# A change to a kernel

A Trainium2 kernel in raw Bass. Each change is traced through the code before it is run; then its result is given, and at the end why.

## The inputs

From the reference program:

~~~python
D_MODEL = 2048
BATCH = 1
SEQ = 256
DEPTH = 1
N_META = 16
CONV_CH = D_MODEL
CONV_WIDTH = 31
GLA_HEADS = 4
GLA_DK = D_MODEL // 2 // GLA_HEADS
GLA_DV = D_MODEL // GLA_HEADS
GLA_GATE_RANK = 16
GLA_TAU = 16.0
GLA_CHUNK = 64
PEER_HEADS = 8
PEER_NKEYS = 128
PEER_N = PEER_NKEYS * PEER_NKEYS
PEER_DK = 256
PEER_TOPK = 16
PEER_TOKEN_BLOCK = 128
EPS = 1e-6
COL_CONV = 2 * CONV_CH
COL_Q = GLA_HEADS * GLA_DK
COL_K = GLA_HEADS * GLA_DK
COL_V = GLA_HEADS * GLA_DV
COL_R = GLA_HEADS * GLA_DV
COL_A = GLA_GATE_RANK
COL_MERGE = 2 * D_MODEL
COL_TOTAL = COL_CONV + COL_Q + COL_K + COL_V + COL_R + COL_A + COL_MERGE
N_MEM = 256
N_MIXERS = 2
EXPAND = 2
INNER = EXPAND * D_MODEL
XA_HEADS = 4
XA_WIDTH = INNER // 4
XA_DIM = XA_WIDTH // XA_HEADS
MIX_WIDTH = INNER - XA_WIDTH
DN_HEAD_DIM = 128
DN_V_HEADS = MIX_WIDTH // DN_HEAD_DIM
DN_QK_HEADS = DN_V_HEADS // 2
DN_QK_WIDTH = DN_QK_HEADS * DN_HEAD_DIM
DN_CONV = 4
DN_CHUNK = 64
SB_HEAD_DIM = 128
SB_BLOCK = 128
def setup_inputs(seed=0):
    out = dict(first_inputs(seed))
    for name, value in second_inputs(seed + 1).items():
        if name != "x":
            out[name + "_2"] = value
    return out
def setup_inputs(seed=0):
    import zlib
    import numpy as np
    out = dict(_drawn_inputs(seed))
    spreads = {}
    factors = {'conv_ln_g': 2.966,
     'conv_ln_b': 3.087,
     'gla_norm_g': 3.449,
     'norm_g_2': 3.802,
     'mem_norm_g_2': 8.0,
     'xa_q_norm_g_2': 8.0,
     'xa_k_norm_g_2': 8.0,
     'dn_out_norm_g_2': 6.136}
    for name, (base, spread) in spreads.items():
        noise = np.random.default_rng([zlib.crc32(name.encode()), seed]).standard_normal(out[name].shape)
        drawn = base * np.exp(spread * noise) if base else spread * noise
        out[name] = __import__('jax').numpy.asarray(drawn.astype(out[name].dtype))
    for name, factor in factors.items():
        out[name] = (out[name] * factor).astype(out[name].dtype)
    return out
~~~

## The kernel

This version passes the check below. Parts that the changes do not touch are left out, as marked.

~~~python
import itertools
import math
from contextlib import ExitStack, contextmanager
import concourse.bass as bass
from concourse import mybir
F32 = mybir.dt.float32
U32 = mybir.dt.uint32
ALU = mybir.AluOpType
ACT = mybir.ActivationFunctionType
AX = mybir.AxisListType
ds = bass.ds
P = 128
D = 2048
# ... lines 14 to 17 left out
MT = TX // P
# ... lines 19 to 38 left out
PH, NKEY, PTOP = 8, 128, 16
CD = 1280
DH = 128
# ... lines 42 to 61 left out
def build(nc, a, out):
# ... lines 63 to 82 left out
    with outer:
# ... lines 84 to 89 left out
        iota = tensor("iota", [P, NKEY])
# ... lines 91 to 93 left out
        keyi = tensor("keyi", [P, 2, PTOP], U32)
        posi = tensor("posi", [P, 3, PTOP], U32)
        idx = tensor("idx", [P, MT * PH, PTOP], U32)
# ... lines 97 to 106 left out
        def load_panels(sp, source, turns, g0, first=1):
            if turns > first:
                with sp.Fori(first, turns) as i:
# ... lines 110 to 126 left out
        first = [x for j in range(KT) for x in (("a", j), ("b", j))]
        first += [("k", t) for t in range(NT)] + [("q", t) for t in range(NT)]
        first += [("v", t) for t in range(KT)] + [("r", t) for t in range(KT)]
        first += [x for t in range(KT) for x in (("m", t), ("y", t))]
        first += [x for t in range(KT) for x in (("g", t), ("o", t))]
        NF = len(first)
# ... lines 133 to 167 left out
        with phase() as c:
# ... lines 169 to 181 left out
            with nc.Block() as block:
# ... lines 183 to 202 left out
                def _(pool):
# ... lines 204 to 206 left out
                    nc.gpsimd.affine_select(out=ident[:, :], in_=ones[:, :], compare_op=ALU.is_equal, fill=0.0,
                                            base=0, pattern=[[-1, P]], channel_multiplier=1).then_inc(id_done, 1)
                    nc.gpsimd.iota(iota[:, :], [[1, NKEY]], base=0, channel_multiplier=0,
# ... lines 210 to 232 left out
                def _(pe):
                    at = [0]
                    def bank_free(n):
                        kind, t = first[n]
# ... lines 237 to 256 left out
                    def stream(upto):
                        for n in range(at[0], upto):
                            kind, t = first[n]
# ... lines 260 to 425 left out
                def _(act):
                    at = [2 * KT]
                    def evict_to(upto):
                        for n in range(at[0], upto):
                            kind, t = first[n]
# ... lines 431 to 452 left out
                    def fade(x, src, by):
                        nc.scalar.activation(x, src, ACT.Exp, scale=1.0 / GTAU).then_inc(by, 1)
# ... lines 455 to 461 left out
                    def o_norm(n):
# ... lines 463 to 468 left out
                        nc.scalar.activation(rsn[:, 0, :], ssn, ACT.Sqrt, bias=eps_c[:, :], scale=1.0 / GDV).then_inc(o_roots, 1)
                    def o_evict(n):
                        act.wait_ge(o_inv, n + 1)
                        for h in range(GH):
                            nc.scalar.activation(o_tok[:, h, :], PS[:, h, :], ACT.Copy, scale=rsn[:, 1, h:h + 1]).then_inc(o_out, 1)
# ... lines 474 to 480 left out
                    for m, rows in enumerate((P, P, NM)):
                        nc.scalar.activation(ss[0:rows, 1, m:m + 1], ss[0:rows, 0, m:m + 1], ACT.Sqrt,
                                             bias=eps_c[0:rows, :], scale=1.0 / D).then_inc(rt_done, 1)
                    act.wait_ge(par_in, 16)
                    for k in range(1, KT, 2):
                        act.wait_ge(tr, k + 1)
                        nc.scalar.activation(xT[:, k, :], PS[:, norm_bank(k), 0:T], ACT.Copy,
                                             scale=pcol("norm1_g", k)).then_inc(ev_act, 1)
# ... lines 489 to 495 left out
                    for half in range(2):
                        evict_to(34 + 2 * half)
                        tb, col, _ = PAR["b_alpha"]
                        for t in range(4 * half, 4 * half + 4):
                            act.wait_ge(z_ready, t + 1)
                            nc.scalar.activation(bT[:, t, :], PS[:, t % 4, 0:T], ACT.Identity,
                                                 bias=par[:, tb, col + t:col + t + 1]).then_inc(z_out, 1)
                    act.wait_ge(z_out, NT)
                    nc.scalar.activation(ls, bT, ACT.Abs).then_inc(lg, 1)
                    act.wait_ge(lg, 1)
                    nc.scalar.activation(ls, ls, ACT.Exp, scale=-1.0).then_inc(lg, 1)
                    act.wait_ge(lg, 2)
                    nc.scalar.activation(ls, ls, ACT.Ln, bias=1.0).then_inc(lg, 1)
# ... lines 509 to 522 left out
                    nc.scalar.activation(rstd, PS[:, 1, 0:TX], ACT.Sqrt, bias=eps_c[:, :], scale=1.0 / D).then_inc(root, 1)
                    evict_to(54)
                    act.wait_ge(normed, 1)
                    for k in range(KT):
                        nc.scalar.activation(conv_y[:, k, :], conv_y[:, k, :], ACT.Silu, bias=pcol("conv_ln_b", k),
                                             scale=pcol("conv_ln_g", k)).then_inc(conv_act, 1)
# ... lines 529 to 555 left out
                def _(dve):
                    at = [0]
                    def evict_to(upto):
                        for n in range(at[0], upto):
                            kind, t = first[n]
# ... lines 561 to 642 left out
                    nc.vector.tensor_tensor_reduce(out=S[:, 0:4, :].rearrange("p t n -> p (t n)"), in0=xtok[:, 1, :], in1=xtok[:, 1, :],
                                                   scale=1.0, scalar=0.0, op0=ALU.mult, op1=ALU.add,
# ... lines 645 to 663 left out
                    done = 0
                    tb, col, _ = PAR["conv_b"]
                    for g in range(KT // 2):
                        dve.wait_ge(glu, 2 * g + 2)
                        for tap in range(CONV_W):
                            for j in (2 * g, 2 * g + 1):
# ... lines 670 to 674 left out
                                else:
                                    dve.wait_ge(taps_done, done - 1)
# ... lines 677 to 679 left out
                                done += 1
# ... lines 681 to 737 left out
        HN, US, GS, VS, OS = MT * PH, 4, 4, 4, 4
        CG = D - CD
        h_tok = spot(0, MT, D)
        xn_tok = spot(4096, MT, D)
        xnT = spot(8192, KT, TX)
        W0 = ring[:, :, :, :].rearrange("p s k n -> p (s k n)").rearrange("p (i t) -> p i t", t=P)
        W1 = spot(4096, NKEY, P)
        weights_of = (W0, W1)
        Ug = spot(12544, US, D)
        mem_tok, kraw, grow = spot(16640, MT, D), spot(20736, 2 * PH, P), spot(33536, D)
        keyT, memT = spot(31488, 2 * PH, P), spot(27392, KT, TX)
        scores = (spot(33536, PH, 2 * NKEY), spot(25344, PH, 2 * NKEY))
        q2T = spot(22272, 2, 2, TX)
        first, second = spot(22272, OS, NKEY), spot(22272 + OS * NKEY, OS, NKEY)
        Vg = spot(23296, GS, CG)
        Vd = spot(23296 + GS * CG, VS, CD)
        assert 23296 + GS * CG + VS * CD <= 31488
        kx, vx = spot(31488, XH * XD // P, TX), spot(33536, MT, XH * XD)
        frow, junk, y_tok, xn2 = spot(4096, D), spot(8192, D), spot(12544, MT, D), spot(16640, MT, D)
        hT, x1 = xnT, h_tok
        _o = [20736]
        def piece(*shape):
            _o[0] += math.prod(shape)
            return spot(_o[0] - math.prod(shape), *shape)
        keys, wall, turned = piece(MT, 2, P), piece(MT, P), piece(3, P)
        ex, den, rden = piece(HN, PTOP), piece(HN), piece(HN)
        dots, gel, negmax = piece(2, PTOP), piece(PTOP), piece(HN)
        assert _o[0] <= 22272
        _o[0] = 23296
        sw2, cand, cand2 = piece(2, NKEY), piece(PTOP * PTOP), piece(PTOP * PTOP)
        val, idxf, posf, best = piece(2, PTOP), piece(2, PTOP), piece(2, PTOP), piece(HN, PTOP)
        hot, ssp, ssm = piece(2, PTOP, PTOP), piece(MT, 8), piece(2, MT)
        rs2, ssf = piece(2, MT), piece(6, MT)
        assert _o[0] <= 25344
        LOWEST = -3.0e38
        LINKS = 20
        WS = 5
        wts = ring[:, :, :, :].rearrange("p s k n -> p (s k n)")[:, 0:WS * KT * P].rearrange("p (s k n) -> p s k n", k=KT, n=P)
        wt_in = [sem(f"wt_in{s}") for s in range(WS)]
        ab_in = sem("wab_in")
# ... lines 778 to 795 stand in the diff
            vg_in = [sem(f"vg_in{s}") for s in range(GS)]
            vd_in = [sem(f"vd_in{s}") for s in range(VS)]
            with nc.Block() as block:
                @block.sync
                def _(sp):
                    for m in range(MT):
                        sp.dma_start(mem_tok[:, m, :], a["mem_2"][0, m * P:(m + 1) * P, :]).then_inc(m_in, 16)
                    load_panels(sp, wout_panel, 2, G_WO)
                    load_panels(sp, wq_panel, 2, G_WQ, 0)
                    load_turn(sp, kvk_panel, 0, G_KK)
                    load_turn(sp, kvv_panel, 0, G_KV)
                    sp.wait_ge(found, HN)
                    sp.wait_ge(tile_ready, KV_END)
                    for i in range(NKEY):
                        if i >= VS:
                            sp.wait_ge(vd_used, i - VS + 1)
                        sp.dma_start(Vd[:, i % VS, :], a["peer_vd"][i * P:(i + 1) * P, :]).then_inc(vd_in[i % VS], 16)
                        if i == 80:
                            sp.wait_ge(vd_used, 32)
                            sp.dma_start(frow, a["normf_g"].unsqueeze(0).broadcast_to([P, D])).then_inc(f_in, 16)
                            sp.dma_start(wab, a["dn_ab"]).then_inc(ab_in, 16)
                    for s in range(WS):
                        sp.wait_ge(vd_used, min(16 * (s + 1), NKEY - 1))
                        sp.dma_start(wts[:, s, :, :], a["dn_tiles"][48 + s]).then_inc(wt_in[s], 16)
                @block.gpsimd
                def _(pool):
                    for m in range(MT):
                        nc.gpsimd.dma_start(h_tok[:, m, :], a["x"][0, m * P:(m + 1) * P, :]).then_inc(x_in, 16)
                    for n, name in enumerate(("peer_k1", "peer_k2")):
                        nc.gpsimd.dma_start(kraw[:, n * PH:(n + 1) * PH, :],
                                            a[name][0].rearrange("h n d -> n h d")).then_inc(k_in, 16)
                    nc.gpsimd.dma_start(grow, a["norm2_g"][0:1, :].broadcast_to([P, D])).then_inc(g_in, 16)
                    for n in range(HN):
                        pool.wait_ge(found, n + 1)
                        for j in range(PTOP):
                            at = n * PTOP + j
                            if at >= US:
                                pool.wait_ge(u_used, at - US + 1)
                                pool.sem_inc(pool_step, 1)
# ... lines 835 to 844 stand in the diff
                            nc.gpsimd.indirect_dma_start(
                                Vg[:, at % GS, :], None, a["peer_vg"],
                                bass.IndirectOffsetOnAxis(ap=idx[:, n, j:j + 1], axis=0)).then_inc(vg_in[at % GS], 16)
                    pool.wait_ge(x_in, 32)
                    pool.wait_ge(k_in, 32)
                    pool.wait_ge(g_in, 16)
                @block.tensor
                def _(pe):
                    def h_transposes(p):
                        pe.wait_ge(h_added, 2 * p + 2)
                        if p == 0:
                            pe.wait_ge(kt_out, 1)
                        elif p >= 2:
                            pe.wait_ge(ht_out, 2 * p - 2)
                        for k in range(2):
                            for m in range(MT):
                                last = nc.tensor.transpose(PS[:, 4 + p % 2, k * TX + m * P:k * TX + (m + 1) * P],
                                                           h_tok[:, m, p * PW + k * P:p * PW + (k + 1) * P], ident[:, :])
                        last.then_inc(ht_done, 1)
                    def mem_transposes(n):
                        pe.wait_ge(m_scaled, MT)
                        if n == 0:
                            pe.wait_ge(kt_out, 1)
                        elif n >= 2:
                            pe.wait_ge(mt_out, 2 * n - 2)
                        for k in range(2):
                            for m in range(MT):
                                last = nc.tensor.transpose(PS[:, 6 + n % 2, k * TX + m * P:k * TX + (m + 1) * P],
                                                           mem_tok[:, m, (2 * n + k) * P:(2 * n + k + 1) * P], ident[:, :])
                        last.then_inc(mt_done, 1)
                    for p in range(2 * RING):
                        s = p % RING
                        pe.wait_ge(slot_loaded[s], 16 * (G_WO // RING + 1 + p // RING))
                        for m in range(MT):
                            n = MT * p + m
                            if n >= 4:
                                pe.wait_ge(h_added, n - 3)
# ... lines 882 to 885 left out
                        if p == 0:
                            pe.wait_ge(k_in, 32)
                            for n in range(2 * PH):
# ... lines 889 to 896 left out
                    def score_products(h):
# ... lines 898 to 903 left out
                        for m in range(MT):
                            for side in range(2):
                                last = nc.tensor.matmul(PS[:, 4 + h % 2, (2 * m + side) * NKEY:(2 * m + side + 1) * NKEY],
                                                        q2T[:, h % 2, side, m * P:(m + 1) * P], keyT[:, side * PH + h, :],
                                                        start=True, stop=True)
                        last.then_inc(sc_done, 1)
                    for h in range(PH):
# ... lines 911 to 929 left out
                    score_products(PH - 1)
                    pe.wait_ge(mt_out, KT)
                    for s in range(RING):
                        pe.wait_ge(slot_loaded[s], 16 * (G_KK // RING + 1))
                        for h in range(TPP):
                            t = s * TPP + h
                            if t < 4:
                                pe.wait_ge(q_out, 2 * PH - 3 + t)
                            else:
                                pe.wait_ge(kk_taken, t - 3)
# ... lines 940 to 943 left out
                    for s in range(RING):
                        pe.wait_ge(slot_loaded[s], 16 * (G_KV // RING + 1))
                        for m in range(MT):
                            t = s * MT + m
                            if t < 4:
                                pe.wait_ge(kk_taken, TPI - 3 + t)
                            else:
                                pe.wait_ge(kv_taken, t - 3)
                            for k in range(KT):
                                last = nc.tensor.matmul(PS[:, t % 4, 0:PW], memT[:, k, m * P:(m + 1) * P], ring[:, s, k, :],
                                                        start=(k == 0), stop=(k == KT - 1))
                            last.then_inc(tile_ready, 1)
                    def pick_transposes(m):
                        pe.wait_ge(found, PH * (m + 1))
                        if m == 0:
                            pe.wait_ge(sc_out, 2 * PH)
                        else:
                            pe.wait_ge(it_out, m)
                        for side in range(2):
                            nc.tensor.transpose(PS[:, 5, side * P:(side + 1) * P], keys[:, m, side, :], ident[:, :])
                        pe.wait_ge(w_ready, PH * (m + 1))
                        nc.tensor.transpose(PS[:, 5, 2 * P:3 * P], wall[:, m, :], ident[:, :]).then_inc(it_done, 1)
                    def dense(i, m):
                        pe.wait_ge(vd_in[i % VS], 16 * (i // VS + 1))
                        if i == 0:
                            pe.wait_ge(w_out, NKEY // 4 * (m + 1))
                            if m == 0:
                                pe.wait_ge(kv_taken, TPI)
                                pe.wait_ge(sc_out, 2 * PH)
                        for at in range(0, CD, BANK):
                            w = min(BANK, CD - at)
                            to = PS[:, 2 * m + at // BANK, :] if w == BANK else PS[:, 4 + m, 0:w]
                            last = nc.tensor.matmul(to, weights_of[m][:, i, :], Vd[:, i % VS, at:at + w],
                                                    start=(i == 0), stop=(i == NKEY - 1))
                        return last
                    for m in range(MT):
                        pick_transposes(m)
                        for t in range(P):
# ... lines 982 to 988 stand in the diff
                            if m and t % 32 == 31:
                                dense(t // 32, 0)
                    for i in range(NKEY):
                        if i >= VS:
                            dense(i, 0)
                        last = dense(i, 1)
                        if i < NKEY - 1:
                            last.then_inc(vd_used, 1)
                        else:
                            last.then_inc(y_dense, 1)
                    for m in range(MT):
                        pe.wait_ge(xn2_ready, m + 1)
                        if m == 0:
                            pe.wait_ge(y_added, 2 * MT)
                        for k in range(KT):
                            last = nc.tensor.transpose(PS[:, k // 2, (k % 2) * TX + m * P:(k % 2) * TX + (m + 1) * P],
                                                       xn2[:, m, k * P:(k + 1) * P], ident[:, :])
                            if m and k % 2:
                                last.then_inc(nt_done, 1)
                @block.scalar
                def _(act):
                    def h_evict(p):
                        act.wait_ge(ht_done, p + 1)
                        for k in range(2):
                            nc.scalar.activation(xnT[:, 2 * p + k, :], PS[:, 4 + p % 2, k * TX:(k + 1) * TX], ACT.Copy,
                                                 scale=pcol("norm2_g", 2 * p + k)).then_inc(ht_out, 1)
                    def h_square(p):
                        for m in range(MT):
                            act.wait_ge(h_added, 2 * p + m + 1)
                            nc.scalar.activation(xn_tok[:, m, p * PW:(p + 1) * PW], h_tok[:, m, p * PW:(p + 1) * PW], ACT.Square,
                                                 accum_out=ssp[:, m, p:p + 1]).then_inc(h_squares, 1)
                    def mem_evict(n):
                        act.wait_ge(mt_done, n + 1)
                        for k in range(2):
                            nc.scalar.activation(memT[:, 2 * n + k, :], PS[:, 6 + n % 2, k * TX:(k + 1) * TX], ACT.Copy,
                                                 scale=pcol("mem_norm_g_2", 2 * n + k)).then_inc(mt_out, 1)
                    for p in range(2 * RING):
                        if p == 1:
# ... lines 1027 to 1033 left out
                            nc.scalar.activation(ssm[:, 1, :], ssm[:, 0, :], ACT.Sqrt, bias=eps_c[:, :], scale=1.0 / D).then_inc(m_roots, 1)
                        if p == 2:
                            act.wait_ge(m_scale, 1)
                            for m in range(MT):
                                nc.scalar.activation(mem_tok[:, m, :], mem_tok[:, m, :], ACT.Copy,
                                                     scale=ssm[:, 0, m:m + 1]).then_inc(m_scaled, 1)
                        if p:
                            h_evict(p - 1)
                            if p >= 4:
                                mem_evict(2 * (p - 4))
                                mem_evict(2 * (p - 4) + 1)
                        if p < 2 * RING - 1:
                            h_square(p)
                    h_evict(2 * RING - 1)
                    h_square(2 * RING - 1)
                    act.wait_ge(h_sum, 1)
                    nc.scalar.activation(rs2[:, 1, :], rs2[:, 0, :], ACT.Sqrt, bias=eps_c[:, :], scale=1.0 / D).then_inc(h_roots, 1)
                    def score_evict(h):
                        act.wait_ge(sc_done, h + 1)
                        if h == 0:
                            act.wait_ge(h_scale, 1)
                            act.wait_ge(xn_done, MT)
                        for m in range(MT):
                            nc.scalar.activation(scores[m][:, h, :], PS[:, 4 + h % 2, m * 2 * NKEY:(m + 1) * 2 * NKEY], ACT.Copy,
                                                 scale=rs2[:, 0, m:m + 1]).then_inc(sc_out, 1)
                    def gates(n):
                        act.wait_ge(max_ready, n + 1)
                        nc.scalar.activation(ex[:, n, :], best[:, n, :], ACT.Exp, bias=negmax[:, n:n + 1],
                                             accum_out=den[:, n:n + 1]).then_inc(exp_ready, 1)
                    def gelu(n):
                        act.wait_ge(u_used, PTOP * (n + 1))
                        if n:
                            act.wait_ge(w_ready, n)
                        nc.scalar.activation(gel, dots[:, n % 2, :], ACT.Gelu).then_inc(gelu_ready, 1)
                    def w_evict(g):
                        m, t = divmod(4 * g, P)
                        act.wait_ge(oh_used, 4 * g + 4)
                        nc.scalar.activation(weights_of[m][:, :, t:t + 4].rearrange("p i t -> p t i"),
                                             PS[:, 6 + g % 2, :].rearrange("p (t i) -> p t i", i=NKEY), ACT.Copy).then_inc(w_out, 1)
# ... lines 1073 to 1080 stand in the diff
                            if h >= 2:
                                act.wait_ge(sc_done, h - 1)
                            nc.scalar.activation(q2T[:, h % 2, side, :], PS[:, (2 * h + side) % 4, 0:TX], ACT.Copy).then_inc(q_out, 1)
                            if h and side == 0:
                                score_evict(h - 1)
                        if h in (4, 6):
                            gates(h // 2 - 2)
                    score_evict(PH - 1)
                    done = 2
                    for n in range(HN):
                        for later in beside.get(n, ()):
                            gates(later)
                            done += 1
                        if n in (2, 3):
                            for t in range(4 * (n - 2), 4 * (n - 1)):
                                act.wait_ge(tile_ready, TPI + TPP * G_KK + t + 1)
                                nc.scalar.activation(kx[:, t, :], PS[:, t % 4, 0:TX], ACT.Copy).then_inc(kk_taken, 1)
                        if n in (4, 5):
                            for t in range(4 * (n - 4), 4 * (n - 3)):
                                act.wait_ge(tile_ready, TPI + TPP * G_KV + t + 1)
# ... lines 1101 to 1115 stand in the diff
                    for m in range(MT):
                        act.wait_ge(y_added, 2 * m + 2)
                        if m:
                            act.wait_ge(f_squares, 2)
                        total(0, h_tok, m)
                        act.wait_ge(f_squares, 2 * m + 1)
                        nc.scalar.activation(ssf[:, 2, m:m + 1], ssf[:, 0, m:m + 1], ACT.Sqrt, bias=eps_c[:, :], scale=1.0 / D).then_inc(f_roots, 1)
                        act.wait_ge(y_ready, m + 1)
                        total(1, y_tok, m)
                        act.wait_ge(f_chain, 3 * m + 2)
                        nc.scalar.activation(ssf[:, 4, m:m + 1], ssf[:, 1, m:m + 1], ACT.Sqrt, bias=eps_c[:, :], scale=1.0 / D).then_inc(f_roots, 1)
                    for k in range(1, KT, 4):
                        act.wait_ge(nt_done, k // 2 + 1)
                        for j in (k - 1, k):
                            nc.scalar.activation(hT[:, j, :], PS[:, j // 2, (j % 2) * TX:(j % 2 + 1) * TX], ACT.Copy,
                                                 scale=pcol("norm_g_2", j)).then_inc(nt_out, 1)
                @block.vector
                def _(dve):
                    dve.wait_ge(x_in, 32)
                    for p in range(2 * RING):
                        if p == 2:
                            dve.wait_ge(m_roots, 1)
                            nc.vector.reciprocal(ssm[:, 0, :], ssm[:, 1, :]).then_inc(m_scale, 1)
                        for m in range(MT):
                            dve.wait_ge(tile_ready, TPI + TPP * G_WO + MT * p + m + 1)
                            hc = h_tok[:, m, p * PW:(p + 1) * PW]
                            nc.vector.tensor_tensor(hc, hc, PS[:, (MT * p + m) % 4, 0:PW], ALU.add).then_inc(h_added, 1)
                    dve.wait_ge(h_squares, 4 * RING)
                    nc.vector.tensor_reduce(rs2[:, 0, :], ssp, axis=AX.X, op=ALU.add).then_inc(h_sum, 1)
                    dve.wait_ge(h_roots, 1)
                    nc.vector.reciprocal(rs2[:, 0, :], rs2[:, 1, :]).then_inc(h_scale, 1)
                    dve.wait_ge(h_scale, 1)
                    dve.wait_ge(g_in, 16)
                    for m in range(MT):
                        nc.vector.scalar_tensor_tensor(xn_tok[:, m, :], h_tok[:, m, :], rs2[:, 0, m:m + 1], grow,
                                                       ALU.mult, ALU.mult).then_inc(xn_done, 1)
                    def search(n):
                        m, h = divmod(n, PH)
# ... lines 1154 to 1177 left out
                            yield from top16(val[:, side, :], keyi[:, side, :], src[:, side, :], sw2[:, side, :])
                        dve.wait_ge(chain, at[0])
                        then(nc.vector.tensor_copy(idxf, keyi[:, :, :]))
                        then(nc.vector.tensor_tensor(cand.rearrange("p (a b) -> p a b", b=PTOP),
                                                     val[:, 0, :].unsqueeze(2).broadcast_to([P, PTOP, PTOP]),
                                                     val[:, 1, :].unsqueeze(1).broadcast_to([P, PTOP, PTOP]), ALU.add))
                        yield
                        dve.wait_ge(chain, at[0])
                        yield from top16(best[:, n, :], posi[:, 0, :], cand, cand2)
                        dve.wait_ge(chain, at[0])
                        nc.vector.tensor_scalar(negmax[:, n:n + 1], best[:, n, 0:1], -1.0, None, ALU.mult).then_inc(max_ready, 1)
                        then(nc.vector.tensor_scalar(posi[:, 1, :], posi[:, 0, :], 4, None, ALU.logical_shift_right))
                        then(nc.vector.tensor_scalar(posi[:, 2, :], posi[:, 0, :], PTOP - 1, None, ALU.bitwise_and))
                        yield
                        dve.wait_ge(chain, at[0])
                        then(nc.vector.tensor_copy(posf, posi[:, 1:3, :]))
                        dve.wait_ge(chain, at[0])
                        then(nc.vector.tensor_tensor(hot, posf.unsqueeze(3).broadcast_to([P, 2, PTOP, PTOP]),
                                                     iota[:, 0:PTOP].unsqueeze(1).unsqueeze(1).broadcast_to([P, 2, PTOP, PTOP]),
                                                     ALU.is_equal))
                        yield
                        dve.wait_ge(chain, at[0])
                        then(nc.vector.tensor_tensor(hot, hot, idxf.unsqueeze(2).broadcast_to([P, 2, PTOP, PTOP]), ALU.mult))
                        yield
                        dve.wait_ge(chain, at[0])
                        picked = keys[:, m, :, h * PTOP:(h + 1) * PTOP]
                        then(nc.vector.tensor_reduce(picked, hot, axis=AX.X, op=ALU.add))
                        yield
                        dve.wait_ge(chain, at[0])
                        nc.vector.scalar_tensor_tensor(idx[:, n, :], picked[:, 0, :], float(NKEY), picked[:, 1, :],
                                                       ALU.mult, ALU.add).then_inc(found, 1)
                        assert at[0] == LINKS * (n + 1), at
                    def weights(n):
                        m, h = divmod(n, PH)
                        dve.wait_ge(exp_ready, n + 1)
                        nc.vector.reciprocal(rden[:, n:n + 1], den[:, n:n + 1]).then_inc(den_ready, 1)
                        dve.wait_ge(den_ready, n + 1)
# ... lines 1215 to 1229 stand in the diff
                    for n in range(HN):
                        runs = beside.get(n, ())
                        steps = itertools.chain.from_iterable(search(later) for later in runs)
                        for j in range(PTOP):
                            at = n * PTOP + j
                            dve.wait_ge(u_in[at % US], 16 * (at // US + 1))
                            nc.vector.tensor_tensor_reduce(out=Ug[:, at % US, :], in0=Ug[:, at % US, :],
                                                           in1=xn_tok[:, n // PH, :], scale=1.0, scalar=0.0, op0=ALU.mult,
                                                           op1=ALU.add, accum_out=dots[:, n % 2, j:j + 1]).then_inc(u_used, 1)
                            if j == 2 and n:
# ... lines 1240 to 1253 stand in the diff
                            at = n * PTOP + j
                            hc = h_tok[:, m, CD:D]
                            dve.wait_ge(vg_in[at % GS], 16 * (at // GS + 1))
                            if at:
                                dve.wait_ge(vg_used, at)
                            nc.vector.scalar_tensor_tensor(hc, Vg[:, at % GS, :], wall[:, m, h * PTOP + j:h * PTOP + j + 1], hc,
                                                           ALU.mult, ALU.add).then_inc(vg_used, 1)
                    dve.wait_ge(y_dense, 1)
                    dve.wait_ge(f_in, 16)
                    def add_dense(m):
                        hc = h_tok[:, m, 0:2 * BANK]
                        nc.vector.tensor_tensor(hc, hc, PS[:, 2 * m:2 * m + 2, :].rearrange("p b n -> p (b n)"),
                                                ALU.add).then_inc(y_added, 1)
                        hc, w = h_tok[:, m, 2 * BANK:CD], CD - 2 * BANK
                        nc.vector.tensor_tensor(hc, hc, PS[:, 4 + m, 0:w], ALU.add).then_inc(y_added, 1)
                        dve.wait_ge(y_added, 2 * m + 2)
                    def scaled(m):
                        nc.vector.tensor_tensor(y_tok[:, m, :], h_tok[:, m, :], frow, ALU.mult).then_inc(y_ready, 1)
                    def row_sums(m):
                        dve.wait_ge(f_roots, 2 * m + 1)
                        nc.vector.reciprocal(ssf[:, 3, m:m + 1], ssf[:, 2, m:m + 1]).then_inc(f_chain, 1)
                        dve.wait_ge(f_chain, 3 * m + 1)
                        dve.wait_ge(f_squares, 2 * m + 2)
                        nc.vector.scalar_tensor_tensor(ssf[:, 1, m:m + 1], ssf[:, 1, m:m + 1], ssf[:, 3, m:m + 1], ssf[:, 3, m:m + 1],
                                                       ALU.mult, ALU.mult).then_inc(f_chain, 1)
                    def second_norm(m):
                        dve.wait_ge(f_roots, 2 * m + 2)
                        nc.vector.reciprocal(ssf[:, 5, m:m + 1], ssf[:, 4, m:m + 1]).then_inc(f_chain, 1)
                        dve.wait_ge(f_chain, 3 * m + 3)
                        nc.vector.tensor_scalar(xn2[:, m, :], y_tok[:, m, :], ssf[:, 3, m:m + 1], ssf[:, 5, m:m + 1], ALU.mult,
                                                ALU.mult).then_inc(xn2_ready, 1)
                    add_dense(0)
                    scaled(0)
                    add_dense(1)
                    row_sums(0)
                    scaled(1)
# ... lines 1290 to 1334 left out
        before = [{kind: sum(1 for x in tiles[:n] if x[0] == kind) for kind in "xcz"} for n in range(NTILE + 1)]
# ... lines 1336 to 1339 left out
        for i in range(NG):
# ... lines 1341 to 1346 left out
            at = done = 0
            for name, n in inner:
                at += n
                upto = total * at // weight
                plan += [(f"g{i}{name}", upto - done)]
                done = upto
# ... lines 1353 to 1382 left out
        SC, XS = DH ** -0.5, XD ** -0.5
# ... lines 1384 to 1395 left out
        with phase() as c:
# ... lines 1397 to 1410 left out
            with nc.Block() as block:
# ... lines 1412 to 1691 left out
                def _(act):
# ... lines 1693 to 1713 left out
                    def norm_roots(n):
                        _, per, scale, _ = norm_jobs[n]
# ... lines 1716 to 1719 left out
                        nc.scalar.activation(rtj[:, 0:w, :], PS[:, 0:w // 2, :].rearrange("p b (t n) -> p (b t) n", n=TX),
                                             ACT.Sqrt, bias=eps_c[:, :], scale=scale).then_inc(roots, 1)
# ... lines 1722 to 1728 left out
                    def out_roots(i):
# ... lines 1730 to 1732 left out
                        nc.scalar.activation(rto[:, :, :], PS[:, 4:6, :].rearrange("p b (t n) -> p (b t) n", n=TX), ACT.Sqrt,
                                             bias=eps_c[:, :], scale=1.0 / DH).then_inc(o_roots, 1)
# ... lines 1735 to 1741 left out
                    nc.scalar.activation(abT[:, 0, :], abT[:, 0, :], ACT.Identity, bias=hlog[:, 1:2]).then_inc(bchain, 1)
                    act.wait_ge(bchain, 1)
                    nc.scalar.activation(tmpa, abT[:, 0, :], ACT.Abs).then_inc(bchain, 1)
                    act.wait_ge(bchain, 2)
                    nc.scalar.activation(tmpa, tmpa, ACT.Exp, scale=-1.0).then_inc(bchain, 1)
                    act.wait_ge(bchain, 3)
                    nc.scalar.activation(tmpa, tmpa, ACT.Ln, bias=1.0).then_inc(bchain, 1)
# ... lines 1749 to 1760 left out
                    for h in range(XH):
                        for m in range(MT):
                            n = MT * h + m
                            act.wait_ge(mx, 2 * MT * (h + 1))
                            nc.scalar.activation(xs[:, n, :], PS[:, 4, m * TX:(m + 1) * TX], ACT.Exp,
                                                 bias=red[:, 1, n:n + 1], scale=XS, accum_out=red[:, 2, n:n + 1]).then_inc(e_done, 1)
# ... lines 1767 to 2033 left out
    for at, w in ((C_MERGE, w_co), (C_MERGE + D, w_go)):
# ... lines 2035 to 2039 left out
    for name, (t, at, rows) in PAR.items():
# ... lines 2041 to 2057 left out
~~~

## The check

Each version is built for the chip and then run in the instruction-level simulator with its race detector on. The run must end, and the outputs must be finite and agree with the reference within bounds. A version can fail by a data race, a semaphore race, a deadlock, NaN or inf, wrong values, a read of memory that it has not written, or a refusal by the build. The simulator fills memory that was never written with NaN and refuses most reads of bytes that still belong to an earlier tile.

## Change 1, to the kernel above

~~~diff
--- before.py
+++ after.py
@@ -778,18 +778,24 @@
         wab = spot(4096 + 3328, KT, 2 * VH)
         beside = {0: (2, 3), 1: (4, 5), 2: (6, 7)}
         beside.update({n: (n + 5,) for n in range(3, HN - 5)})
-        FIRST_HOT = 12
+        FIRST_HOT = PH + 1
+        STEPS = (HN - FIRST_HOT) * PTOP
+        def hot_tokens(at):
+            s = at - FIRST_HOT * PTOP
+            return range(s * P // STEPS, (s + 1) * P // STEPS) if s >= 0 else range(0)
         with phase() as c:
             (x_in, g_in, k_in, m_in, f_in, kt_tr, kt_out, h_added, h_squares, ht_done, ht_out, m_squares, m_roots,
              m_scale, m_scaled, mt_done, mt_out, h_sum, h_roots, h_scale, xn_done, q_out, sc_done, sc_out, chain, max_ready,
-             exp_ready, found, den_ready, u_used, gelu_ready, w_ready, kk_taken, kv_taken, it_done, it_out, oh_ready, oh_used, w_done,
+             exp_ready, found, den_ready, u_used, gelu_ready, w_ready, kk_taken, kv_taken, it_done, it_out, hot_pool, hot_abs, hot_act,
+             hot_dve, oh_used, w_done,
              w_out, vd_used, vg_used, y_dense, y_added, f_squares, f_roots, f_scale, y_ready, f_chain, xn2_ready, nt_done,
              nt_out, pool_step, dve_step, pe_step) = (sem("p_" + n) for n in (
                 "x_in", "norm2_in", "keys_in", "mem_in", "normf_in", "keys_transposed", "keys_out", "h_added", "h_squares",
                 "h_transposed", "h_transposed_out", "mem_squares", "mem_roots", "mem_scale", "mem_scaled", "mem_transposed", "mem_out", "h_sum",
                 "h_roots", "h_scale", "xn_done", "q_out", "scores_done", "scores_out", "search_chain", "max_ready", "exp_ready",
                 "found", "den_ready", "u_used", "gelu_ready", "weights_ready", "kk_taken", "kv_taken", "picks_transposed",
-                "picks_out", "onehot_ready", "onehot_used", "scatter_done", "scatter_out", "vd_used", "vg_used", "y_dense",
+                "picks_out", "onehot_pool", "onehot_distance", "onehot_act", "onehot_dve", "onehot_used", "scatter_done",
+                "scatter_out", "vd_used", "vg_used", "y_dense",
                 "y_added", "f_squares", "f_roots", "f_scale", "y_ready", "f_chain", "xn2_ready", "xn2_transposed", "hT_out", "pool_step",
                 "dve_step", "pe_step"))
             u_in = [sem(f"u_in{s}") for s in range(US)]
@@ -835,10 +841,22 @@
                             nc.gpsimd.indirect_dma_start(
                                 Ug[:, at % US, :], None, a["peer_u"][0],
                                 bass.IndirectOffsetOnAxis(ap=idx[:, n, j:j + 1], axis=0)).then_inc(u_in[at % US], 16)
+                            for t in hot_tokens(at):
+                                pool.wait_ge(it_out, 1)
+                                if t >= OS:
+                                    pool.wait_ge(oh_used, t - OS + 1)
+                                nc.gpsimd.tensor_scalar(first[:, t % OS, :], iota[:, :], turned[:, 0, t:t + 1],
+                                                        turned[:, 2, t:t + 1], ALU.is_equal, ALU.mult).then_inc(hot_pool, 1)
                     pool.wait_ge(exp_ready, HN)
                     for n in range(HN):
                         for j in range(PTOP):
                             at = n * PTOP + j
+                            if at == GS:
+                                for t in range(P, MT * P):
+                                    pool.wait_ge(it_out, MT)
+                                    pool.wait_ge(oh_used, t - OS + 1)
+                                    nc.gpsimd.tensor_scalar(second[:, t % OS, :], iota[:, :], turned[:, 1, t - P:t - P + 1],
+                                                            None, ALU.is_equal).then_inc(hot_pool, 1)
                             if at >= GS:
                                 pool.wait_ge(vg_used, at - GS + 1)
                                 pool.sem_inc(pool_step, 1)
@@ -982,7 +1000,11 @@
                             n = m * P + t
                             if t % 4 == 0 and n >= 8:
                                 pe.wait_ge(w_out, n // 4 - 1)
-                            pe.wait_ge(oh_ready, n + 1)
+                            pe.wait_ge(hot_pool, n + 1)
+                            if m == 0:
+                                pe.wait_ge(hot_act, n + 1)
+                            else:
+                                pe.wait_ge(hot_dve, t + 1)
                             last = nc.tensor.matmul(PS[:, 6 + (n // 4) % 2, (t % 4) * P:(t % 4 + 1) * P], second[:, n % OS, :],
                                                     first[:, n % OS, :], start=True, stop=True)
                             last.then_inc(oh_used, 1)
@@ -1073,8 +1095,18 @@
                     def picks_evict(m):
                         act.wait_ge(it_done, m + 1)
                         if m:
-                            act.wait_ge(oh_ready, P * m)
+                            act.wait_ge(hot_pool, P)
+                            act.wait_ge(hot_act, P)
                         nc.scalar.activation(turned, PS[:, 5, 0:3 * P].rearrange("p (a n) -> p a n", n=P), ACT.Copy).then_inc(it_out, 1)
+                    def second_hot(t):
+                        act.wait_ge(it_out, 1)
+                        if t >= OS:
+                            act.wait_ge(oh_used, t - OS + 1)
+                        nc.scalar.activation(second[:, t % OS, :], iota[:, :], ACT.Abs, bias=turned[:, 1, t:t + 1],
+                                             scale=-1.0).then_inc(hot_abs, 1)
+                        act.wait_ge(hot_abs, t + 1)
+                        nc.scalar.activation(second[:, t % OS, :], second[:, t % OS, :], ACT.Relu, bias=1.0,
+                                             scale=-1.0).then_inc(hot_act, 1)
                     for h in range(PH):
                         for side in range(2):
                             act.wait_ge(tile_ready, TPI + TPP * G_WQ + 2 * h + side + 1)
@@ -1101,15 +1133,17 @@
                                 act.wait_ge(found, PH)
                                 nc.scalar.activation(vx[:, t % MT, (t // MT) * PW:(t // MT + 1) * PW], PS[:, t % 4, 0:PW],
                                                      ACT.Copy).then_inc(kv_taken, 1)
-                        if n == FIRST_HOT - 2:
+                        if n == PH:
                             picks_evict(0)
-                        if n >= FIRST_HOT:
-                            for g in range(8 * (n - FIRST_HOT), 8 * (n - FIRST_HOT) + 8):
-                                w_evict(g)
+                        for j in range(PTOP):
+                            for t in hot_tokens(n * PTOP + j):
+                                second_hot(t)
+                                if t % 4 == 3 and t > 3:
+                                    w_evict(t // 4 - 1)
                         gelu(n)
                     assert done == HN
                     picks_evict(1)
-                    for g in range(P // 4, MT * P // 4):
+                    for g in range(P // 4 - 1, MT * P // 4):
                         w_evict(g)
                     def total(n, src, m):
                         nc.scalar.activation(junk, src[:, m, :], ACT.Square, accum_out=ssf[:, n, m:m + 1]).then_inc(f_squares, 1)
@@ -1215,15 +1249,13 @@
                         dve.wait_ge(gelu_ready, n + 1)
                         nc.vector.scalar_tensor_tensor(wall[:, m, h * PTOP:(h + 1) * PTOP], gel, rden[:, n:n + 1], ex[:, n, :],
                                                        ALU.mult, ALU.mult).then_inc(w_ready, 1)
-                    def one_hots(n):
+                    def first_hot(n):
                         m, t = divmod(n, P)
                         if t == 0:
                             dve.wait_ge(it_out, m + 1)
-                        if n >= OS:
-                            dve.wait_ge(oh_used, n - OS + 1)
-                        nc.vector.tensor_scalar(second[:, n % OS, :], iota[:, :], turned[:, 1, t:t + 1], None, ALU.is_equal)
+                        dve.wait_ge(oh_used, n - OS + 1)
                         nc.vector.tensor_scalar(first[:, n % OS, :], iota[:, :], turned[:, 0, t:t + 1], turned[:, 2, t:t + 1],
-                                                ALU.is_equal, ALU.mult).then_inc(oh_ready, 1)
+                                                ALU.is_equal, ALU.mult).then_inc(hot_dve, 1)
                     for n in range(2):
                         for _ in search(n):
                             pass
@@ -1240,14 +1272,11 @@
                                 weights(n - 1)
                             for _ in range(len(runs) + (j % 4 == 3)):
                                 next(steps, None)
-                            if n >= FIRST_HOT:
-                                for t in range(2):
-                                    one_hots(2 * (at - FIRST_HOT * PTOP) + t)
                         for _ in steps:
                             pass
                     weights(HN - 1)
                     for n in range(P, MT * P):
-                        one_hots(n)
+                        first_hot(n)
                     for n in range(HN):
                         m, h = divmod(n, PH)
                         for j in range(PTOP):
~~~

### Trace

1. The hunks, in the diff's order.
   - Setup: `FIRST_HOT` goes from 12 to `PH + 1` = 9. `STEPS` and `hot_tokens(at)` are new. `oh_ready` is split into `hot_pool`, `hot_abs`, `hot_act`, `hot_dve`.
   - Pool: after each U gather it writes `first[:, t % OS, :]` for tokens 0..127. At V gather `at == GS` it writes `second` for tokens 128..255.
   - PE: each scatter matmul waits for `hot_pool` plus `hot_act` (m=0) or `hot_dve` (m=1).
   - ACT: `picks_evict` has new waits, and `second_hot(t)` (Abs, then Relu) is new.
   - ACT loop: `picks_evict(0)` moves to n=8. `second_hot` and `w_evict` run inside n >= 9, and the tail starts at group 31.
   - DVE: `one_hots` becomes `first_hot` for tokens 128..255 only, and the m=0 one-hots leave the DVE loop.

2. Token numbers. STEPS = (16-9)*16 = 112. For at=144, s=0 gives range(0,1). s=1, 2, 3 give tokens 1, 2, 3, since 4*128//112 = 4. s=4 gives token 4 (640//112 = 5). s=7 gives range(8, 9), and s=111 gives range(126, 128). Tokens 0..127 are covered once, in order, on both Pool and ACT.

3. Values. ACT computes |turned1 - iota| with scale -1 and bias `turned[:, 1, t]`, then relu(1 - that). That is 1 at equality and 0 for other integers. `act.wait_ge(hot_abs, t + 1)` stands between the two instructions. `hot_abs` rises once per token, so the count agrees.

4. Operand legality. Pool's `tensor_scalar` reads `iota` and `turned` and writes `first`, all of them SBUF. ACT's bias is a [P,1] operand. Nothing on Pool touches PSUM.

5. Memory. `first` is at 22272..22784 and `second` at 22784..23296, over `q2T` (22272..23296). Could a one-hot land under a late score matmul? Both writers wait for `it_out` 1. That follows `it_done` 1, which PE raises after `score_products(PH - 1)`. TensorE matmuls complete in program order by the Trainium skill's tensor engine page, so `q2T` is finished by then.

6. `turned` being overwritten. `picks_evict(1)` waits for `hot_pool` 128 and `hot_act` 128, so every m=0 reader has completed. Pool's m=1 writes wait for `it_out` 2. Slot reuse waits for `oh_used` t-3 on each writer. This holds.

7. Does `picks_evict(0)` at n=8 get its input? PE needs `found` 8 and `w_ready` 8. `w_ready` 8 is `weights(7)`, issued by DVE at n=8, j=2, and it needs `gelu_ready` 8. ACT issued `gelu(7)` at the end of n=7. Pool carries no tokens at n=8, so gathers flow and ACT gets through.

8. PSUM groups. PE at token 8 waits for `w_out` 1. ACT issues `w_evict(0)` at t=7 with `oh_used` 4, which comes before `second_hot(8)`. The last group in the loop is 30 at t=127, and the tail starts at 31. No gap and no cycle here.

9. Order within n=9 on ACT. The body begins
   `for later in beside.get(n, ()): gates(later)`
   and the `second_hot` loop comes after it. `beside.update({n: (n + 5,) for n in range(3, HN - 5)})` covers n=3..10, so beside[9] = (14,). ACT therefore starts n=9 with `gates(14)`, whose wait is `max_ready` >= 15. Where does DVE raise that? In `search(14)`, which DVE advances only in its own n=9, through `next(steps, None)` after each U product.

10. Can DVE get that far while ACT stands in `gates(14)`? Pool at n=9:
   - at=144: gather, token 0, no `oh_used` wait.
   - at=145, 146, 147: gather, tokens 1, 2, 3, no `oh_used` wait.
   - at=148: gather issued, then token 4 with `pool.wait_ge(oh_used, 1)`.

   `oh_used` 1 needs PE's matmul for token 0, which waits for `hot_act` 1. That comes from `second_hot(0)`, behind `gates(14)` in ACT's program. Pool stops with gathers through 148 issued.

11. DVE side. It consumes at=144..148 (j=0..4), then stands at j=5 on `u_in[149 % 4]`, whose gather Pool has not issued. `weights(8)` at j=2 needs `gelu_ready` 9, given by ACT's `gelu(8)` in n=8, so DVE does reach j=5. The calls to next number 1+1+1+2+1 = 6.

12. Is `max_ready` within six resumptions? `search` must first pass two side `top16` calls, the yield after `cand`, and the third `top16`. The body of `top16` is left out, but counts bound it. LINKS = 20 and the printed `then` calls outside it number 8 (idxf, cand, two shifts/masks, posf, hot, mult, reduce). That leaves 12, four chained links per `top16`. In n=9, with its one search, the loop offers 16 + 4 = 20 resumptions. The printed yields number five (after cand, the shifts, hot, mult, reduce), so five per `top16` would fill 20 exactly. Then `max_ready` needs the 17th resumption. Two yields per `top16` would already put it on the eighth. Only one yield per call would fit, and the budget of 20 speaks against that.

13. Could `max_ready` 15 come from another place? The prologue runs searches 0 and 1, n=0..2 run 2..7, and n=3..8 run 8..13. Search 14 belongs to n=9 alone. In the earlier code hot work began at n=12, past the last search at n=10, so this overlap is new.

14. The cycle: ACT waits for DVE's `max_ready` 15. DVE waits for `u_in` of gather 149. Pool waits for `oh_used` 1. PE waits for `hot_act` 1, which sits behind ACT's wait. No engine can advance, on any timing.

15. The later places, briefly. Pool's m=1 block at `at == GS` follows V gathers 0..3. It waits for `it_out` 2 and `oh_used`, fed by PE, ACT's tail and DVE's `first_hot`, none of which needs V gather 4. It is sound but not reached. The changed semaphores each have one incrementing engine.

16. Weighing: values, memory order and operands close. The four-engine cycle in n=9 is met on every schedule, with the hidden yields of `top16` the only reservation. The run is expected to stop with all four engines waiting.

Verdict before the run: it deadlocks (chance of passing: 5 in 100).

### Result

The version deadlocked.

~~~text
DeadlockException: Deadlock detected!
simulate(): machine quiescent with 22 timeline(s) still parked — deadlock:
  core 0 I-12109: parked on SemWait { wait: SyncWait { sync_type: semaphore, id: 136, ant_name: Some("p_max_ready"), wait_mode: sem_ge_imm, wait_value: Some(15), wait_reg: None }, receive_overhead_ns: 8 }
  core 0 I-14108: parked on SemWait { wait: SyncWait { sync_type: semaphore, id: 170, ant_name: Some("u_in1"), wait_mode: sem_ge_imm, wait_value: Some(608), wait_reg: None }, receive_overhead_ns: 7 }
[cut]
~~~

## Trying a fix

Step 14's cycle: `p_max_ready` at 15 is ACT in `gates(14)`; `u_in1` at 608 = 16 * 38 is DVE awaiting gather 149. The rest is cut. `gates(15)` repeats it at n=10. ACT must issue each turn's `second_hot` calls before its gates, so moving that loop cures both.

~~~diff
--- before.py
+++ after.py
@@ -1121,7 +1121,4 @@
                     done = 2
                     for n in range(HN):
-                        for later in beside.get(n, ()):
-                            gates(later)
-                            done += 1
                         if n in (2, 3):
                             for t in range(4 * (n - 2), 4 * (n - 1)):
@@ -1141,4 +1138,7 @@
                                 if t % 4 == 3 and t > 3:
                                     w_evict(t // 4 - 1)
+                        for later in beside.get(n, ()):
+                            gates(later)
+                            done += 1
                         gelu(n)
                     assert done == HN
~~~

In n=9 ACT now serves tokens 0..17 before `gates(14)`, so Pool can issue gathers through 159 and DVE can finish `search(14)`; n=10 follows the same order. `gelu(n)` still follows the gates, and `weights` needs those exponentials only later. The gates of n=2..8 now stand behind `kx`, `vx` and `picks_evict(0)`, none of which needs them in the printed lines. A left-out wait or a hidden race remains possible, but is unlikely. Chance of passing: 86 in 100.

The patched version passed the check.

The pass confirms that the patched order runs through n=9 and n=10; no run tested n=10 alone, and nothing ran on a chip. The patch cures the fault and gives up the earlier issue of the gates.

"The gates of n=2..8 now stand behind `kx`, `vx` and `picks_evict(0)`" is false for n=6 and 7. "none of which needs them" is false too: `picks_evict(0)` needs `gates(6)` and `gates(7)`, issued earlier. "ACT must issue each turn's `second_hot` calls before its gates" is stricter than the need: only those calls must come first without which DVE cannot reach the awaited `max_ready`, and the left-out yields of `top16` decide how many they are.

## Why change 1 failed

The rule comes from the code's waits and each engine's program order: a wait may not stand ahead of the work that its own producer needs in order to reach the awaited count. Before the change `gates(15)`, the last, ran in n=10, while one-hot work began at n=12, so the two never met. A chip would hang too: the Trainium skill's page on debugging hangs lists an unsatisfiable set of semaphore waits as a cause. Not run there.

The trace in hindsight. The forecast was right, and steps 9 to 14 decided it. The message bears out both ends of the cycle that it prints; the Pool and PE ends rest on the code.

Step 12 rested on left-out lines: the yields of `top16`, and the assumption that all 12 remaining links belong to it. The result settles what mattered, since six resumptions of `search(14)` did not reach its `max_ready`; it does not show how many yields or links each `top16` has. The pass of the patched version also supports steps 3 to 8 and 15 as far as the simulator goes.

To carry over. When per-item work that feeds other engines is moved into a loop on an in-order engine, check each wait that precedes it in the same iteration: if the awaited producer can reach the awaited count only once that work is delivered, the loop closes a cycle.
